# A change to a kernel

A Trainium2 kernel in Tile. Each change is traced through the code before it is run; then its result is given, and at the end why.

## The inputs

From the reference program:

~~~python
D_MODEL = 1024
BATCH = 1
SEQ = 1024
DEPTH = 1
MEM_TOKENS = 256
S5_WIDTH = D_MODEL // 4
S5_GROUP_CH = 16
S5_GROUPS = S5_WIDTH // S5_GROUP_CH
S5_STATE = 64
S5_MAX_RE = -1e-4
S5_DT_MIN = 1e-3
S5_DT_MAX = 1e-1
MLA_HEADS = 8
MLA_NOPE_DIM = 64
MLA_ROPE_DIM = 32
MLA_QK_DIM = MLA_NOPE_DIM + MLA_ROPE_DIM
MLA_V_DIM = 64
MLA_Q_RANK = D_MODEL // 4
MLA_KV_RANK = D_MODEL // 4
ROPE_THETA = 10000.0
Q_BLOCK = 128
XATTN_HEADS = 4
XATTN_HEAD_DIM = D_MODEL // XATTN_HEADS
MLP_HIDDEN = 4 * D_MODEL
LN_EPS = 1e-5
RMS_EPS = 1e-6
NEG_INF = -1e30
POS_OFFSET_MAX = 4096
DN_ALPHA = (2.0 * DEPTH) ** 0.25
DN_BETA = (8.0 * DEPTH) ** -0.25
IN_S5 = S5_WIDTH
IN_Q = MLA_Q_RANK
IN_KV = MLA_KV_RANK
IN_KR = MLA_ROPE_DIM
IN_GATE = 2 * D_MODEL
IN_WIDTH = IN_S5 + IN_Q + IN_KV + IN_KR + IN_GATE
kernel_name = "hybrid_s5_mla_gated_deepnorm_layer"
_first_inputs = setup_inputs
_narrow_inputs = setup_inputs
~~~

The reference program's inputs, by name, type and shape:

~~~text
x: float32 [1, 1024, 1024]
mem: float32 [1, 256, 1024]
positions: int32 [1, 1024]
ln_in_g: float32 [1024]
ln_in_b: float32 [1024]
w_in: float32 [1, 1024, 2848]
s5_lam_re: float32 [1, 16, 64]
s5_lam_im: float32 [1, 16, 64]
s5_log_dt: float32 [1, 16]
s5_b_re: float32 [1, 16, 64, 16]
s5_b_im: float32 [1, 16, 64, 16]
s5_c_re: float32 [1, 16, 16, 64]
s5_c_im: float32 [1, 16, 16, 64]
s5_d: float32 [1, 256]
w_glu: float32 [1, 256, 2048]
q_norm_g: float32 [1, 256]
w_uq: float32 [1, 256, 768]
kv_norm_g: float32 [1, 256]
w_ukv: float32 [1, 256, 1024]
w_oa: float32 [1, 512, 1024]
w_o: float32 [1, 1024, 1024]
ln1_g: float32 [1, 1024]
ln1_b: float32 [1, 1024]
w_xq: float32 [1, 1024, 1024]
w_xk: float32 [1, 1024, 1024]
w_xv: float32 [1, 1024, 1024]
w_xo: float32 [1, 1024, 1024]
ln2_g: float32 [1, 1024]
ln2_b: float32 [1, 1024]
w_up: float32 [1, 1024, 4096]
w_down: float32 [1, 4096, 1024]
ln3_g: float32 [1, 1024]
ln3_b: float32 [1, 1024]
~~~

## The kernel

This version passes the check below. Parts that the changes do not touch are left out, as marked.

~~~python
import math
from contextlib import ExitStack
import numpy as np
import concourse.bass as bass
import concourse.tile as tile
from concourse import mybir
F32 = mybir.dt.float32
FR = mybir.dt.float32r
BF = mybir.dt.bfloat16
I32 = mybir.dt.int32
AF = mybir.ActivationFunctionType
ALU = mybir.AluOpType
AX = mybir.AxisListType
T = 1024
D = 1024
NT = 8
G, PST, H = 16, 64, 16
ALPHA = 2.0 ** 0.25
LN_EPS = 1e-5
RMS_EPS = 1e-6
C_ID, C_DELTA, C_INV = 0, 128, 144
C_W = 160
S_LR, S_LI, S_DT, S_D, S_BR, S_BI, S_CR, S_CI = 0, 8, 16, 24, 40, 168, 296, 424
S_W = 552
V_LNIN, V_LN1, V_LN2, V_QG, V_KG = 0, 16, 32, 48, 50
V_W = 52
INV = (1.0, 0.5623413324356079, 0.3162277638912201, 0.17782793939113617, 0.10000000149011612, 0.05623413249850273,
# ... lines 28 to 31 left out
class ByK:
    def __init__(self, slots):
        self.s = slots
    def get(self, k, t0, n):
        return self.s[k][0][:, t0:t0 + n], self.s[k][1][:, t0:t0 + n]
class ByHalf:
    def __init__(self, halves):
        self.s = halves
    def get(self, k, t0, n):
        h, l = self.s[t0 // 512][k // 2]
        o = (k % 2) * 512 + t0 % 512
        return h[:, o:o + n], l[:, o:o + n]
class K:
    def __init__(self, tc, ctx, a):
        self.tc, self.nc, self.a = tc, tc.nc, a
        self.pool = ctx.enter_context(tc.tile_pool(name="sb", bufs=1))
        self.ps = ctx.enter_context(tc.tile_pool(name="ps", bufs=1, space=bass.MemoryType.PSUM))
        self.dr = ctx.enter_context(tc.tile_pool(name="dr", bufs=1, space=bass.MemoryType.DRAM))
        self.n = 0
    NB = {"a": 31, "w": 8, "raw": 2, "x": 8, "t": 4, "ps1": 4, "ps2": 2}
    def nm(self, s):
        self.n += 1
        return f"{s}{self.n}"
    def slot(self, tag="a"):
        return self.pool.tile([128, 1024], F32, tag=tag, bufs=self.NB[tag], name=self.nm("s" + tag))
    def half(self):
        return self.pool.tile([128, 512], F32, tag="t", bufs=self.NB["t"], name=self.nm("t"))
    def small(self, shape, dt=F32, tag=None, bufs=1):
        n = self.nm("c")
        return self.pool.tile(shape, dt, tag=tag or n, bufs=bufs, name=n)
    def bank(self):
        return self.ps.tile([128, 512], F32, tag="ps1", bufs=self.NB["ps1"], name=self.nm("b"))
    def bank2(self):
        return self.ps.tile([128, 1024], F32, tag="ps2", bufs=self.NB["ps2"], name=self.nm("bb"))
    def split_w(self, src, cols=1024, tag="w"):
        nc = self.nc
        if cols <= 512:
            z = self.slot(tag)
            hi, lo = z[:, 0:512], z[:, 512:1024]
        else:
            hi, lo = self.slot(tag), self.slot(tag)
        raw = self.slot("raw")
        nc.sync.dma_start(raw[:, :cols], src)
        nc.scalar.copy(hi[:, :cols].bitcast(FR), raw[:, :cols])
        nc.gpsimd.tensor_sub(lo[:, :cols].bitcast(FR), raw[:, :cols], hi[:, :cols])
        return hi, lo
    def mm3(self, out, A, B, start, stop):
        mm = self.nc.tensor.matmul
        mm(out, A[0].bitcast(FR), B[0].bitcast(FR), start=start, stop=False)
        mm(out, A[0].bitcast(FR), B[1].bitcast(FR), start=False, stop=False)
        mm(out, A[1].bitcast(FR), B[0].bitcast(FR), start=False, stop=stop)
    def rsqrt(self, v, n):
        nc = self.nc
        y = self.small([128, 8], tag="nwy", bufs=2)[:, :n]
        t = self.small([128, 8], tag="nwt", bufs=2)[:, :n]
        yi, vi = y.bitcast(I32), v.bitcast(I32)
        nc.vector.tensor_scalar(yi, vi, 1, None, op0=ALU.logical_shift_right)
        nc.vector.tensor_scalar(yi, yi, -1, 0x5F3759DF, op0=ALU.mult, op1=ALU.add)
        for _ in range(3):
            nc.vector.tensor_mul(t, y, y)
            nc.vector.scalar_tensor_tensor(t, t, -0.5, v, op0=ALU.mult, op1=ALU.mult)
            nc.vector.scalar_tensor_tensor(y, t, 1.5, y, op0=ALU.add, op1=ALU.mult)
        return y
    def ln_stats(self, tiles):
        nc = self.nc
        n = len(tiles)
        mv = self.small([128, 8, 2], tag="mv", bufs=2)
        for i, x in enumerate(tiles):
            st = self.small([128, 2, 6], tag="bst", bufs=4)
            nc.vector.bn_stats(st[:, 0, :], x[:, 0:512])
            nc.vector.bn_stats(st[:, 1, :], x[:, 512:1024])
            nc.vector.bn_aggr(mv[:, i, :], st)
        v = self.small([128, 8], tag="lnv", bufs=2)[:, :n]
        nc.vector.tensor_scalar(v, mv[:, :n, 1], LN_EPS, None, op0=ALU.add)
        y = self.rsqrt(v, n)
        for i, x in enumerate(tiles):
            nc.vector.tensor_scalar(x, x, mv[:, i, 0:1], y[:, i:i + 1], op0=ALU.subtract, op1=ALU.mult)
        return mv, y
    def to_feature(self, tiles, nk, scale, bias, dst):
        nc = self.nc
        for k in range(nk):
            b = self.bank()
            for j, x in enumerate(tiles):
                nc.tensor.transpose(b[:, j * 128:(j + 1) * 128], x[:, k * 128:(k + 1) * 128], self.ident)
            hi, lo = dst(k)
            t = self.half()
            for z in (hi.bitcast(FR), t):
                if bias is None:
                    nc.scalar.activation(z, b, AF.Copy, scale=scale[:, k:k + 1])
                else:
                    nc.scalar.activation(z, b, AF.Identity, scale=scale[:, k:k + 1], bias=bias[:, k:k + 1])
            (nc.gpsimd if k % 3 == 2 else nc.vector).tensor_sub(lo.bitcast(FR), t, hi)
    def ln_T(self, tiles, voff, dst):
        self.to_feature(tiles, 8, self.vec[:, voff:voff + 8], self.vec[:, voff + 8:voff + 16], dst)
    def ln_half(self, tiles, voff):
        sl = [(self.slot(), self.slot()) for _ in range(4)]
        def dst(k):
            o = (k % 2) * 512
            return sl[k // 2][0][:, o:o + 512], sl[k // 2][1][:, o:o + 512]
        self.ln_T(tiles, voff, dst)
        return sl
    def residual(self, tiles, i):
        nc = self.nc
        gb = []
        for j in range(2):
            t = self.slot("w")
            nc.sync.dma_start(t, self.a["lnrow"][2 * i + j:2 * i + j + 1, :].broadcast_to([128, 1024]))
            nc.scalar.mul(t, t, ALPHA)
            gb.append(t)
        for x in tiles:
            nc.vector.tensor_mul(x, x, gb[0])
            nc.gpsimd.tensor_add(x, x, gb[1])
    def ws_gemm(self, src, KT, rhs, halves, epi, W=None):
        hi, lo = W or self.split_w(src, KT * 128)
        for hf in halves:
            b = self.bank()
            for k in range(KT):
                w = (hi[:, k * 128:(k + 1) * 128], lo[:, k * 128:(k + 1) * 128])
                self.mm3(b, w, rhs(k, hf), k == 0, k == KT - 1)
            epi(hf, b)
    def accumulate(self, acc, lhs, wsrc, kps, whole=False):
        nc = self.nc
        def load(nh):
            return [self.split_w(wsrc[kp, nh].rearrange("p k n -> p (k n)")) for kp in kps]
        def one(t, nh, W):
            b = self.bank()
            for i, kp in enumerate(kps):
                for j in range(2):
                    w = (W[i][0][:, j * 512:(j + 1) * 512], W[i][1][:, j * 512:(j + 1) * 512])
                    self.mm3(b, lhs(2 * kp + j, t), w, i == 0 and j == 0, i == len(kps) - 1 and j == 1)
            v = acc[t][:, nh * 512:(nh + 1) * 512]
            nc.vector.tensor_add(v, b, v)
        if whole:
            W = [load(0), load(1)]
# ... lines 166 to 168 left out
        else:
            for nh in range(2):
                W = load(nh)
                for t in range(NT):
                    one(t, nh, W)
    def exp_small(self, x, n, tmp):
        nc = self.nc
        V = nc.vector
        k, r, p, e = tmp
        V.tensor_scalar(x, x, -175.0, 100.0, op0=ALU.max, op1=ALU.min)
        V.tensor_scalar(k, x, 1.4426950408889634, 12582912.0, op0=ALU.mult, op1=ALU.add)
        V.tensor_scalar(k, k, 12582912.0, None, op0=ALU.subtract)
# ... lines 181 to 187 left out
        V.tensor_scalar(p, p, 1.0, None, op0=ALU.add)
        V.tensor_scalar(e, k, 0.5, 12582912.0, op0=ALU.mult, op1=ALU.add)
        V.tensor_scalar(e, e, 12582912.0, None, op0=ALU.subtract)
# ... lines 191 to 197 left out
    def sincos(self, s, c, x, tmp):
        V = self.nc.vector
        q, p, m = tmp
        V.tensor_scalar(q, x, INV2PI, 12582912.0, op0=ALU.mult, op1=ALU.add)
        V.tensor_scalar(q, q, 12582912.0, None, op0=ALU.subtract)
        for c0 in PIO2:
            V.scalar_tensor_tensor(x, q, -c0, x, op0=ALU.mult, op1=ALU.add)
        V.tensor_scalar(m, q, 0.25, 12582912.0, op0=ALU.mult, op1=ALU.add)
        V.tensor_scalar(m, m, 12582912.0, None, op0=ALU.subtract)
# ... lines 207 to 213 left out
        V.scalar_tensor_tensor(s, p, 1.0, x, op0=ALU.add, op1=ALU.mult)
# ... lines 215 to 219 left out
        V.tensor_scalar(c, p, 1.0, None, op0=ALU.add)
        V.tensor_scalar(p, q, -1.0, None, op0=ALU.mult)
        V.tensor_tensor(p, p, q, op=ALU.max)
        V.tensor_scalar(m, p, -1.0, 2.0, op0=ALU.mult, op1=ALU.add)
        V.tensor_mul(q, q, m)
        V.tensor_scalar(m, m, 1.0, None, op0=ALU.subtract)
# ... lines 226 to 231 left out
    def cmul(self, E, or_, oi, ar, ai, br, bi, t):
        E.tensor_mul(or_, ar, br)
        E.tensor_mul(t, ai, bi)
        E.tensor_sub(or_, or_, t)
        E.tensor_mul(oi, ar, bi)
        E.tensor_mul(t, ai, br)
        E.tensor_add(oi, oi, t)
def body(tc, ctx, a, dbg=None):
    k_ = K(tc, ctx, a)
    nc = tc.nc
    V, A, PE, GP = nc.vector, nc.scalar, nc.tensor, nc.gpsimd
    cst = k_.small([128, C_W])
    nc.sync.dma_start(cst, a["cst"])
    X = []
    for t in range(4):
        x = k_.slot("x")
        nc.sync.dma_start(x, a["x"][t * 128:(t + 1) * 128, :])
        X.append(x)
    vec = k_.small([128, V_W])
    nc.sync.dma_start(vec, a["vec"])
    k_.vec = vec
    ident = cst[:, C_ID:C_ID + 128]
    k_.ident = ident
    cb = k_.small([128, 256], BF)
    nc.sync.dma_start(cb, a["cstb"])
    idb, maskb = cb[:, 0:128], cb[:, 128:256]
    h0 = ByK([(k_.slot(), k_.slot()) for _ in range(8)])
    mv0 = k_.small([128, 8])
    rs0 = k_.small([128, 8])
    Wc = []
    for hf in range(2):
        if hf == 1:
            X = []
            for t in range(4, 8):
                x = k_.slot("x")
                nc.sync.dma_start(x, a["x"][t * 128:(t + 1) * 128, :])
                X.append(x)
        mv, y = k_.ln_stats(X)
        V.tensor_copy(mv0[:, hf * 4:hf * 4 + 4], mv[:, 0:4, 0])
        V.tensor_copy(rs0[:, hf * 4:hf * 4 + 4], y)
        if hf == 0:
            for kp in range(4):
                Wc.append(k_.split_w(a["w_c"][kp].rearrange("p k n -> p (k n)")))
        k_.ln_T(X, V_LNIN, lambda k: h0.get(k, hf * 512, 512))
    Wu = []
    for i in range(3):
        n = 3 if i < 2 else 2
        Wu.append(k_.split_w(a["w_u"][:, 3 * i:3 * i + n, :].rearrange("p k n -> p (k n)"), n * 288))
    cT = ByK([(k_.slot(), k_.slot()) for _ in range(4)])
    def c_gemm(hf):
        ts_ = range(4)
        b2 = [k_.bank2(), k_.bank2()]
        bs = [b2[t // 2][:, (t % 2) * 512:(t % 2 + 1) * 512] for t in ts_]
        for k in range(8):
# ... lines 286 to 290 left out
        tl = [xs[t // 2][:, (t % 2) * 512:(t % 2 + 1) * 512] for t in ts_]
        sq = k_.small([128, 8], tag="rmss", bufs=2)
        for t in ts_:
            (V.tensor_copy if t % 2 else A.copy)(tl[t], bs[t])
        for t in ts_:
            junk = k_.half()
            for i in range(2):
                A.activation(junk[:, i * 256:(i + 1) * 256], tl[t][:, i * 256:(i + 1) * 256], AF.Square,
                             accum_out=sq[:, 2 * t + i:2 * t + i + 1])
        V.tensor_scalar(sq, sq, 1.0 / 256, RMS_EPS, op0=ALU.mult, op1=ALU.add)
        y = k_.rsqrt(sq, 8)
        for t in ts_:
            for i in range(2):
                z = tl[t][:, i * 256:(i + 1) * 256]
                V.tensor_scalar(z, z, y[:, 2 * t + i:2 * t + i + 1], None, op0=ALU.mult)
        return tl
    def c_T(hf, tl):
        k_.to_feature(tl, 4, vec[:, V_QG:V_QG + 4], None, lambda k: cT.get(k, hf * 512, 512))
# ... lines 309 to 316 left out
    for s in range(8):
# ... lines 318 to 320 left out
        for k in range(8):
            w = Wu[k // 3]
            c = (k % 3) * 288
            wv = (w[0][:, c:c + 288], w[1][:, c:c + 288])
            st = tuple(z.rearrange("p (c s) -> p s c", s=8)[:, s, :] for z in h0.get(k, 0, 1024))
            k_.mm3(b[:, 0:288], st, wv, k == 0, k == 7)
        for q in range(2):
            A.copy(Uc[q].rearrange("p (g s h) -> p g s h", s=8, h=16)[:, :, 7 - s, :],
# ... lines 329 to 333 left out
    def s5t(n):
        o = off[0]
        off[0] += 8 * n
        return s5[:, o:o + 8 * n].rearrange("p (a b) -> p a b", b=8)
    posi = k_.small([128, 16], I32)
    nc.sync.dma_start(posi, a["pos"])
    posf = k_.small([128, 16])
    V.tensor_copy(posf, posi)
    sc = k_.slot()
# ... lines 343 to 350 left out
    k_.exp_small(dt, 8, e4)
    V.tensor_scalar(lr, lr, -1e-4, None, op0=ALU.min)
    V.tensor_mul(ang[:, 256:264], li, dt)
    mag = sm[:, 4, :]
# ... lines 355 to 367 left out
    V.tensor_add(den, den, t8)
    V.reciprocal(den, den)
    V.tensor_scalar(nr, apr[:, 1, :], 1.0, None, op0=ALU.subtract)
    V.tensor_mul(fr, nr, lr)
# ... lines 372 to 382 left out
    def v3(off):
        return s5[:, off:off + 128].rearrange("p (g h) -> p g h", h=16)
    br, bi, cr, ci = v3(S_BR), v3(S_BI), v3(S_CR), v3(S_CI)
    bbt = tmp
# ... lines 387 to 392 left out
    def pw(z, lo):
        return z[:, lo:lo + 8, :].rearrange("p w g -> p g w").unsqueeze(3).broadcast_to([128, 8, 8, 16])
    def bh(z):
        return z.unsqueeze(2).broadcast_to([128, 8, 8, 16])
    g4r, g4i, o4r, o4i = w4(Gr), w4(Gi), w4(Or), w4(Oi)
    GP.tensor_mul(g4r, pw(apr, 0), bh(bbr))
    V.tensor_mul(t4, pw(api, 0), bh(bbi))
    V.tensor_sub(g4r, g4r, t4)
    GP.tensor_mul(g4i, pw(apr, 0), bh(bbi))
    V.tensor_mul(t4, pw(api, 0), bh(bbr))
    V.tensor_add(g4i, g4i, t4)
    GP.tensor_mul(o4r, pw(apr, 1), bh(cr))
    V.tensor_mul(t4, pw(api, 1), bh(ci))
    V.tensor_sub(o4r, o4r, t4)
    GP.tensor_mul(o4i, pw(apr, 1), bh(ci))
    V.tensor_mul(t4, pw(api, 1), bh(cr))
    V.scalar_tensor_tensor(o4i, o4i, -1.0, t4, op0=ALU.mult, op1=ALU.subtract)
    nci = bt_
    V.tensor_scalar(nci, ci, -1.0, None, op0=ALU.mult)
    d_ga = k_.dr.tile([8, 128, 1024], F32, name="d_ga")
    d_ms = k_.dr.tile([8, 128, 1024], F32, name="d_ms")
    r0_ = lambda k, hf: h0.get(k, hf * 512, 512)
    def ga_gemm(m):
        def epi(hf, b):
            t = k_.half()
            A.activation(t, b, AF.Sigmoid)
            nc.sync.dma_start(d_ga[m, :, hf * 512:(hf + 1) * 512], t)
        k_.ws_gemm(a["w_ga"][m].rearrange("p k n -> p (k n)"), 8, r0_, (0, 1), epi)
# ... lines 421 to 423 left out
    for (src_, dst_) in ((Gr, Gmr), (Gi, Gmi)):
        for q in range(2):
            b = k_.bank()
            for j in range(4):
                gp = 4 * q + j
                PE.transpose(b[:, j * 128:(j + 1) * 128], src_[:, gp * 128:(gp + 1) * 128], ident)
            A.copy(dst_[:, q * 512:(q + 1) * 512], b)
    kb = [k_.bank(), k_.bank()]
    for g in range(G):
        two, gp = g % 2, g // 2
        r0 = two * 64
        o = kb[two][:, gp * 16:(gp + 1) * 16]
        PE.matmul(o, Gr[r0:r0 + 64, gp * 128:(gp + 1) * 128], cr[r0:r0 + 64, gp, :], start=True, stop=False)
        PE.matmul(o, Gi[r0:r0 + 64, gp * 128:(gp + 1) * 128], nci[r0:r0 + 64, gp, :], start=False, stop=True)
    Ko = k_.half()
    dd = k_.half()
# ... lines 440 to 445 left out
    for z in Tt:
        GP.memset(z, 0.0)
    for t in range(8):
        n = 16 * (t + 1)
# ... lines 450 to 457 left out
    V.tensor_tensor(kta, kx, cs, op=ALU.mult)
    V.tensor_tensor(ktb, kx, sn, op=ALU.mult)
# ... lines 460 to 462 left out
    for q in range(2):
        b = k_.bank()
        for j in range(4):
            PE.transpose(b[0:96, j * 128:(j + 1) * 128], krs[:, 4 * q + j, :], ident)
        bv = b[64:96].rearrange("p (s c) -> p s c", s=4)
        hv, lv = (z.rearrange("p (c s) -> p s c", s=8)[64:96, 4 * q:4 * q + 4, :] for z in krT)
# ... lines 469 to 471 left out
    for q in range(4):
        b = k_.bank()
        for j in range(4):
            g = 4 * q + j
            PE.transpose(b[:, j * 128:(j + 1) * 128], Uc[g // 8][:, (g % 8) * 128:(g % 8 + 1) * 128], ident)
        A.copy(Ug[q // 2][:, (q % 2) * 512:(q % 2 + 1) * 512], b)
    ug = lambda g: Ug[g // 8][:, (g % 8) * 128:(g % 8 + 1) * 128]
    Xr, Xi = k_.slot("x"), k_.slot("x")
    for (Xs, Gm) in ((Xr, Gmr), (Xi, Gmi)):
        x3 = Xs.rearrange("p (g c) -> p g c", c=128)
        V.memset(x3[:, :, 0:1], 0.0)
        for q in range(2):
            b = k_.bank()
            for j in range(4):
                gp = 4 * q + j
                for two in range(2):
                    PE.matmul(b[two * 64:two * 64 + 64, j * 128:(j + 1) * 128],
                              Gm[:, gp * 128 + two * 64:gp * 128 + two * 64 + 64], ug(2 * gp + two), start=True, stop=True)
            A.copy(x3[:, 4 * q:4 * q + 4, 1:128], b.rearrange("p (g c) -> p g c", c=128)[:, :, 0:127])
    sct = [k_.slot("x"), k_.slot("x")]
    v4 = lambda z: z.rearrange("p (g b j) -> p g b j", b=16, j=8)
    xr4, xi4 = v4(Xr), v4(Xi)
    def cmac(dr, di, ar, ai, br_, bi_, ts, shape):
        V.tensor_tensor(ts[0], ar, br_, op=ALU.mult)
        V.tensor_tensor(ts[1], ai, bi_, op=ALU.mult)
        V.tensor_tensor(ts[2], ar, bi_, op=ALU.mult)
        V.tensor_tensor(ts[3], ai, br_, op=ALU.mult)
        V.tensor_sub(ts[0], ts[0], ts[1])
        V.tensor_add(ts[2], ts[2], ts[3])
        V.tensor_add(dr, dr, ts[0])
        V.tensor_add(di, di, ts[2])
    a8r, a8i = apr[:, 8, :], api[:, 8, :]
    ts = [sct[0][:, i * 128:(i + 1) * 128].rearrange("p (g b) -> p g b", b=16) for i in range(4)]
    e16 = lambda z: z.unsqueeze(2).broadcast_to([128, 8, 16])
    for j in range(1, 8):
        cmac(xr4[:, :, :, j], xi4[:, :, :, j], e16(a8r), e16(a8i), xr4[:, :, :, j - 1], xi4[:, :, :, j - 1], ts, None)
    pr = s5t(8)
    pi = s5t(8)
    V.tensor_copy(pr[:, 0, :], a8r)
    V.tensor_copy(pi[:, 0, :], a8i)
    tq = sct[0][:, 512:544].rearrange("p (a b) -> p a b", b=8)
    for n in (1, 2, 4):
        k_.cmul(V, pr[:, n:2 * n, :], pi[:, n:2 * n, :], pr[:, 0:n, :], pi[:, 0:n, :],
                pr[:, n - 1:n, :].broadcast_to([128, n, 8]), pi[:, n - 1:n, :].broadcast_to([128, n, 8]), tq[:, 0:n, :])
    sqr = s5t(4)
    sqi = s5t(4)
    V.tensor_copy(sqr[:, 0, :], pr[:, 7, :])
    V.tensor_copy(sqi[:, 0, :], pi[:, 7, :])
    for n in range(1, 4):
        k_.cmul(V, sqr[:, n, :], sqi[:, n, :], sqr[:, n - 1, :], sqi[:, n - 1, :], sqr[:, n - 1, :], sqi[:, n - 1, :], tq[:, 0, :])
    for n in range(4):
        d = 1 << n
        w = 16 - d
        ew = lambda z: z[:, n, :].unsqueeze(2).broadcast_to([128, 8, w])
        cmac(xr4[:, :, d:, 7], xi4[:, :, d:, 7], ew(sqr), ew(sqi), xr4[:, :, :w, 7], xi4[:, :, :w, 7],
             [z[:, :, 0:w] for z in ts], None)
    sh = [128, 8, 15, 7]
    eb = lambda z: z[:, :, 0:15, 7].unsqueeze(3).broadcast_to(sh)
    pb = lambda z: z[:, 0:7, :].rearrange("p w g -> p g w").unsqueeze(2).broadcast_to(sh)
    s4 = [v4(z)[:, :, 0:15, 0:7] for z in sct]
    for (X_, y1, y2, op) in ((xr4, xr4, xi4, ALU.subtract), (xi4, xi4, xr4, ALU.add)):
        V.tensor_tensor(s4[0], pb(pr), eb(y1), op=ALU.mult)
        GP.tensor_tensor(s4[1], pb(pi), eb(y2), op=ALU.mult)
        V.tensor_tensor(s4[0], s4[0], s4[1], op=op)
        V.tensor_add(X_[:, :, 1:, 0:7], X_[:, :, 1:, 0:7], s4[0])
    for m in range(3, 7):
        ga_gemm(m)
    Yt = [k_.slot("x"), k_.slot("x")]
    for q in range(2):
        for two in range(2):
            b = k_.bank()
            r0 = two * 64
            for j in range(4):
                gp = 4 * q + j
                g = 2 * gp + two
                o = b[:, j * 128:(j + 1) * 128]
                PE.matmul(o, ug(g), Tt[q].rearrange("p (t g h) -> p g t h", t=8, h=16)[:, g % 8], start=True, stop=False)
                PE.matmul(o, Xr[r0:r0 + 64, gp * 128:(gp + 1) * 128], Or[r0:r0 + 64, gp * 128:(gp + 1) * 128], start=False, stop=False)
                PE.matmul(o, Xi[r0:r0 + 64, gp * 128:(gp + 1) * 128], Oi[r0:r0 + 64, gp * 128:(gp + 1) * 128], start=False, stop=True)
            A.activation(Yt[q].rearrange("p (t j two h) -> p two j t h", t=8, two=2, h=16)[:, two],
                         b.rearrange("p (g t h) -> p g t h", t=8, h=16), AF.Gelu)
    ga_gemm(7)
    yT = ByK([(k_.slot(), k_.slot()) for _ in range(2)])
    for q in range(2):
        y4 = Yt[q].rearrange("p (t n) -> p t n", t=8)
        for z in range(2):
            b = k_.bank()
            for j in range(4):
                PE.transpose(b[:, j * 128:(j + 1) * 128], y4[:, 4 * z + j], ident)
            bv = b.rearrange("p (t c) -> p t c", t=4)
            hv, lv = (w.rearrange("p (c t) -> p t c", t=8)[:, 4 * z:4 * z + 4, :] for w in yT.s[q])
            A.copy(hv.bitcast(FR), bv)
            V.tensor_sub(lv.bitcast(FR), bv, hv)
    for m in range(8):
        Wg = k_.split_w(a["w_gs"][m].rearrange("p k n -> p (k n)"))
        Wl = k_.split_w(a["w_glu"][m], 512)
        for hf in range(2):
            st = {}
            k_.ws_gemm(None, 8, r0_, (hf,), lambda _, b: st.__setitem__("g", b), W=Wg)
            tg, tb = k_.half(), k_.half()
            A.activation(tg, st["g"], AF.Sigmoid)
            ry = lambda k, h_: yT.get(k, h_ * 512, 512)
            k_.ws_gemm(None, 2, ry, (hf,), lambda _, b: st.__setitem__("b", b), W=(Wl[0][:, 256:512], Wl[1][:, 256:512]))
            A.activation(tb, st["b"], AF.Sigmoid)
            k_.ws_gemm(None, 2, ry, (hf,), lambda _, b: st.__setitem__("a", b), W=(Wl[0][:, 0:256], Wl[1][:, 0:256]))
            V.tensor_mul(tb, st["a"], tb)
            GP.tensor_mul(tb, tb, tg)
            nc.sync.dma_start(d_ms[m, :, hf * 512:(hf + 1) * 512], tb)
    SC = 96 ** -0.5
    VV = [k_.slot() for _ in range(4)]
    Q = [[k_.slot() for _ in range(4)] for _ in range(2)]
    for z in (cos_t, sin_t):
        V.tensor_scalar(z[:, 0:128], z[:, 0:128], SC, None, op0=ALU.mult)
    def v_gemm(h4):
        Wv = k_.split_w(a["w_v"][h4], 512)
        for t in range(8):
            b = k_.bank()
            for k in range(2):
                k_.mm3(b[:, 0:256], cT.get(2 + k, t * 128, 128),
                       (Wv[0][:, k * 256:(k + 1) * 256], Wv[1][:, k * 256:(k + 1) * 256]), k == 0, k == 1)
            vv = VV[t // 2][:, (t % 2) * 512:(t % 2 + 1) * 512].rearrange("p (h z d) -> p h z d", h=4, z=2)
            bv = b[:, 0:256].rearrange("p (h d) -> p h d", h=4)
            A.copy(vv[:, :, 0, :].bitcast(FR), bv)
            V.tensor_sub(vv[:, :, 1, :].bitcast(FR), bv, vv[:, :, 0, :])
    def q_gemm(h4):
        Wq = k_.split_w(a["w_q"][h4], 768)
        for t in range(8):
            b = k_.bank()
            for k in range(2):
                k_.mm3(b[:, 0:384], cT.get(k, t * 128, 128),
                       (Wq[0][:, k * 384:(k + 1) * 384], Wq[1][:, k * 384:(k + 1) * 384]), k == 0, k == 1)
            qv = Q[h4][t // 2][:, (t % 2) * 384:(t % 2 + 1) * 384].rearrange("p (h d) -> p h d", h=4)
            bv = b[:, 0:384].rearrange("p (h d) -> p h d", h=4)
            A.mul(qv[:, :, 0:64], bv[:, :, 0:64], SC)
            shp = [128, 4, 2, 16]
            cs = cos_t[:, t * 16:(t + 1) * 16].unsqueeze(1).unsqueeze(1).broadcast_to(shp)
            sn = sin_t[:, t * 16:(t + 1) * 16].unsqueeze(1).unsqueeze(1).broadcast_to(shp)
            rt = k_.half()
            ta, tb = (rt[:, i * 128:(i + 1) * 128].rearrange("p (h a f) -> p h a f", h=4, a=2) for i in range(2))
            bx = bv[:, :, 64:96].rearrange("p h (a f) -> p h a f", a=2)
            V.tensor_tensor(ta, bx, cs, op=ALU.mult)
            V.tensor_tensor(tb, bx, sn, op=ALU.mult)
            V.tensor_sub(qv[:, :, 64:80], ta[:, :, 0, :], tb[:, :, 1, :])
            V.tensor_add(qv[:, :, 80:96], ta[:, :, 1, :], tb[:, :, 0, :])
    kT, qTs, oT, Ps = {}, {}, [], {}
    def k_gemm(pair):
        for p in range(2):
            kT[2 * pair + p] = (k_.slot(), k_.slot())
            for z in range(2):
                GP.tensor_scalar(kT[2 * pair + p][z][64:96, :].bitcast(FR), krT[z][64:96, :], 1.0, 1.0,
                                 op0=ALU.mult, op1=ALU.mult)
        def epik(hf, b):
            for p in range(2):
                hi, lo = (z[0:64, hf * 512:(hf + 1) * 512] for z in kT[2 * pair + p])
                src = b[p * 64:p * 64 + 64, :]
                A.copy(hi.bitcast(FR), src)
                V.tensor_sub(lo.bitcast(FR), src, hi)
        k_.ws_gemm(None, 2, lambda k, hf: cT.get(2 + k, hf * 512, 512), (0, 1), epik,
                   W=tuple(z[:, pair * 256:(pair + 1) * 256] for z in Wk))
    def q_prep(h):
        qTs[h] = (k_.slot(), k_.slot())
        for g in range(2):
            b = k_.bank()
            for j in range(4):
                t = 4 * g + j
                c = (t % 2) * 384 + (h % 4) * 96
                PE.transpose(b[0:96, j * 128:(j + 1) * 128], Q[h // 4][t // 2][:, c:c + 96], ident)
            hi, lo = (z[0:96, g * 512:(g + 1) * 512] for z in qTs[h])
            A.copy(hi.bitcast(FR), b[0:96, :])
            V.tensor_sub(lo.bitcast(FR), b[0:96, :], hi)
    def scores(h, g):
        P = Ps[h, g] = []
        for j in range(4):
            i = 4 * g + j
            nk = 128 * (i + 1)
            if g == 0:
                if j % 2 == 0:
                    s4 = k_.bank2()
                s2 = s4[:, (j % 2) * 512:(j % 2 + 1) * 512]
            else:
                s2 = k_.bank2()
            for n0 in range(0, nk, 512):
                n = min(512, nk - n0)
                qh, ql = (z[0:96, i * 128:(i + 1) * 128].bitcast(FR) for z in qTs[h])
                kh, kl = (z[0:96, n0:n0 + n].bitcast(FR) for z in kT[h])
                PE.matmul(s2[:, n0:n0 + n], qh, kh, start=True, stop=False)
                if n0 + n == nk:
                    PE.matmul(s2[:, nk - 128:nk], idb, maskb, start=False, stop=False)
                PE.matmul(s2[:, n0:n0 + n], qh, kl, start=False, stop=False)
                PE.matmul(s2[:, n0:n0 + n], ql, kh, start=False, stop=True)
            st = k_.small([128, 4], tag="sst", bufs=6)
            V.tensor_reduce(st[:, 1:2], s2[:, 0:nk], axis=AX.X, op=ALU.max, negate=True)
            pt = k_.slot("x")
            A.activation(pt[:, 0:nk], s2[:, 0:nk], AF.Exp, bias=st[:, 1:2], accum_out=st[:, 2:3])
            V.reciprocal(st[:, 3:4], st[:, 2:3])
            GP.tensor_scalar(pt[:, 0:nk], pt[:, 0:nk], st[:, 3:4], 1.0, op0=ALU.mult, op1=ALU.mult)
            P.append(pt)
            yield
    def values(h, g, tag):
        P = Ps.pop((h, g))
        p = h % 2
        if g == 0 and p == 0:
            oT.append((k_.slot(), k_.slot()))
        po = k_.bank()
        nkt = 4 * g + 4
        last = None
        for kt in [0] + list(range(max(1, 4 * g), nkt)) + list(range(1, 4 * g)):
            j0 = max(0, kt - 4 * g)
            c0 = j0 * 128
            b = k_.bank()
            for j in range(j0, 4):
                PE.transpose(b[:, j * 128:(j + 1) * 128], P[j][:, kt * 128:(kt + 1) * 128], ident)
            PT = k_.slot(tag)
            hi, lo = PT[:, c0:512], PT[:, 512 + c0:1024]
            A.copy(hi.bitcast(FR), b[:, c0:512])
            V.tensor_sub(lo.bitcast(FR), b[:, c0:512], hi)
            c = (kt % 2) * 512 + (h % 4) * 128
            v = VV[kt // 2][:, c:c + 128].bitcast(FR)
            PE.matmul(po[:, c0:512], v, hi.bitcast(FR), start=(kt == 0), stop=False)
            if kt == 0:
                last = (v, lo.bitcast(FR))
            else:
                PE.matmul(po[:, c0:512], v, lo.bitcast(FR), start=False, stop=False)
            yield
        PE.matmul(po, last[0], last[1], start=False, stop=True)
        t, o = k_.half(), k_.half()
        A.copy(t[0:64, :], po[64:128, :])
        rr = slice(p * 64, p * 64 + 64)
        V.tensor_add(o[rr, :], po[0:64, :], t[0:64, :])
        hi, lo = (z[rr, g * 512:(g + 1) * 512] for z in oT[-1])
        GP.tensor_scalar(hi.bitcast(FR), o[rr, :], 1.0, 1.0, op0=ALU.mult, op1=ALU.mult)
        GP.tensor_sub(lo.bitcast(FR), o[rr, :], hi)
    v_gemm(0)
    q_gemm(0)
    Wk = k_.split_w(a["w_k"])
    k_gemm(0)
    q_gemm(1)
    units = [(h, g) for h in range(8) for g in range(2)]
    def front(h, g):
        if g == 0:
            if h % 2 == 0 and h:
                k_gemm(h // 2)
            q_prep(h)
        return scores(h, g)
    def drain(*gens):
        gens = [x for x in gens if x]
        while gens:
            for x in list(gens):
                for _ in range(2 if len(gens) > 1 and x is gens[-1] else 1):
                    if next(x, "end") == "end" and x in gens:
                        gens.remove(x)
    drain(front(0, 0))
    for i, (h, g) in enumerate(units):
        nxt = front(*units[i + 1]) if i + 1 < len(units) else None
        if (h, g) == (4, 0):
            v_gemm(1)
        drain(nxt, values(h, g, "w" if i < len(units) - 3 else "a"))
        if i == len(units) - 4:
            d_g = k_.dr.tile([1, 16], F32, name="d_g")
            gate = nc.sync.dma_start(d_g, oT[-1][0][0:1, 0:16])
    oT = ByK(oT)
    ctx.enter_context(tc.issue_after(getattr(gate, "ins", gate)))
    mg = []
    for m in range(8):
        W = k_.split_w(a["w_oa"][m].rearrange("p k n -> p (k n)"), 512)
        ga, ms = k_.slot("w"), k_.slot("w")
        nc.sync.dma_start(ga, d_ga[m])
        nc.sync.dma_start(ms, d_ms[m])
        hi, lo = k_.slot(), k_.slot()
        def epi(hf, b):
            s_ = slice(hf * 512, (hf + 1) * 512)
            V.tensor_mul(ga[:, s_], b, ga[:, s_])
            GP.tensor_add(ga[:, s_], ga[:, s_], ms[:, s_])
            A.copy(hi[:, s_].bitcast(FR), ga[:, s_])
            V.tensor_sub(lo[:, s_].bitcast(FR), ga[:, s_], hi[:, s_])
        k_.ws_gemm(None, 4, lambda k, hf: oT.get(k, hf * 512, 512), (0, 1), epi, W=W)
        mg.append((hi, lo))
    mg = ByK(mg)
    R = []
    for t in range(8):
        x = k_.slot("x")
        nc.sync.dma_start(x, a["x"][t * 128:(t + 1) * 128, :])
        V.tensor_scalar(x, x, mv0[:, t:t + 1], rs0[:, t:t + 1], op0=ALU.subtract, op1=ALU.mult)
        R.append(x)
    k_.residual(R, 0)
    for kg in range(2):
        k_.accumulate(R, lambda k, t: mg.get(k, t * 128, 128), a["w_o"], [2 * kg, 2 * kg + 1])
    h1 = []
    for hf in range(2):
        k_.ln_stats(R[4 * hf:4 * hf + 4])
        h1.append(k_.ln_half(R[4 * hf:4 * hf + 4], V_LN1))
    h1 = ByHalf(h1)
    M = [k_.slot("w") for _ in range(2)]
    for i in range(2):
        nc.sync.dma_start(M[i], a["mem"][i * 128:(i + 1) * 128, :])
    mT = [(k_.slot(), k_.slot()) for _ in range(2)]
    for k2 in range(4):
        b = k_.bank()
        for j in range(2):
            for i in range(2):
                c = (2 * k2 + j) * 128
                PE.transpose(b[:, j * 256 + i * 128:j * 256 + (i + 1) * 128], M[i][:, c:c + 128], ident)
        hi, lo = (z[:, (k2 % 2) * 512:(k2 % 2 + 1) * 512] for z in mT[k2 // 2])
        A.copy(hi.bitcast(FR), b)
        V.tensor_sub(lo.bitcast(FR), b, hi)
    mk = lambda k: tuple(z[:, (k % 4) * 256:(k % 4 + 1) * 256] for z in mT[k // 4])
    xk = [(k_.slot(), k_.slot()) for _ in range(2)]
    for m in range(8):
        W = k_.split_w(a["w_xk"][m].rearrange("p k n -> p (k n)"))
        b = k_.bank()
        for k in range(8):
            k_.mm3(b[:, 0:256], tuple(z[:, k * 128:(k + 1) * 128] for z in W), mk(k), k == 0, k == 7)
        hi, lo = (z[:, (m % 4) * 256:(m % 4 + 1) * 256] for z in xk[m // 4])
        A.copy(hi.bitcast(FR), b[:, 0:256])
        V.tensor_sub(lo.bitcast(FR), b[:, 0:256], hi)
    xv = [(k_.slot(), k_.slot()) for _ in range(2)]
    for nh in range(2):
        bs = [k_.bank(), k_.bank()]
        for kp in range(4):
            W = k_.split_w(a["w_xv"][kp, nh].rearrange("p k n -> p (k n)"))
            for i in range(2):
                for j in range(2):
                    k = 2 * kp + j
                    k_.mm3(bs[i], tuple(z[:, i * 128:(i + 1) * 128] for z in mk(k)),
                           tuple(z[:, j * 512:(j + 1) * 512] for z in W), k == 0, k == 7)
        for i in range(2):
            hi, lo = (z[:, nh * 512:(nh + 1) * 512] for z in xv[i])
            A.copy(hi.bitcast(FR), bs[i])
            V.tensor_sub(lo.bitcast(FR), bs[i], hi)
    k_.residual(R, 1)
    def xq_gemm(hf, hd):
        sl = (k_.slot(), k_.slot())
        for d in range(2):
            def epi(_, b):
                hi, lo = (z[:, d * 512:(d + 1) * 512] for z in sl)
                A.copy(hi.bitcast(FR), b)
                V.tensor_sub(lo.bitcast(FR), b, hi)
            k_.ws_gemm(a["w_xq"][2 * hd + d].rearrange("p k n -> p (k n)"), 8,
                       lambda k, h_: h1.get(k, h_ * 512, 512), (hf,), epi)
        return sl
    XS = 256 ** -0.5
    def xscores(hd, q):
        P = k_.slot()
        for j2 in range(2):
            b = k_.bank2()
            for j in range(2):
                for d in range(2):
                    m = 2 * hd + d
# ... lines 820 to 822 left out
            bv = b.rearrange("p (j n) -> p j n", j=2)[:, :, 0:256]
            st = k_.small([128, 4, 2], tag="xst", bufs=4)
            V.tensor_reduce(st[:, 0, :], bv, axis=AX.X, op=ALU.max)
            V.tensor_scalar(st[:, 1, :], st[:, 0, :], -XS, None, op0=ALU.mult)
            for j in range(2):
                pv = P[:, (2 * j2 + j) * 256:(2 * j2 + j + 1) * 256]
                A.activation(pv, bv[:, j, :], AF.Exp, scale=XS, bias=st[:, 1, j:j + 1], accum_out=st[:, 2, j:j + 1])
            V.reciprocal(st[:, 3, :], st[:, 2, :])
            for j in range(2):
                pv = P[:, (2 * j2 + j) * 256:(2 * j2 + j + 1) * 256]
                GP.tensor_scalar(pv, pv, st[:, 3, j:j + 1], 1.0, op0=ALU.mult, op1=ALU.mult)
        return P
    def xvalues(hd, P):
        PT = []
        for kt in range(2):
            b = k_.bank()
            for j in range(4):
                PE.transpose(b[:, j * 128:(j + 1) * 128], P[:, j * 256 + kt * 128:j * 256 + (kt + 1) * 128], ident)
            z = k_.slot()
            A.copy(z[:, 0:512].bitcast(FR), b)
            V.tensor_sub(z[:, 512:1024].bitcast(FR), b, z[:, 0:512])
            PT.append((z[:, 0:512], z[:, 512:1024]))
        sl = (k_.slot(), k_.slot())
        for d in range(2):
# ... lines 847 to 852 left out
            V.tensor_sub(lo.bitcast(FR), b, hi)
        return sl
    xu = [(hf, hd) for hf in range(2) for hd in range(4)]
    xq = {(0, hd): xq_gemm(0, hd) for hd in range(4)}
    xq[1, 0] = xq_gemm(1, 0)
    ox = [[], []]
    nxt = xscores(0, xq.pop((0, 0)))
    for i, (hf, hd) in enumerate(xu):
        cur = nxt
        if hf == 0 and hd < 3:
            xq[1, hd + 1] = xq_gemm(1, hd + 1)
        if i + 1 < 8:
            nxt = xscores(xu[i + 1][1], xq.pop(xu[i + 1]))
        ox[hf].append(xvalues(hd, cur))
    ox = ByHalf(ox)
    for kg in range(2):
        k_.accumulate(R, lambda k, t: ox.get(k, t * 128, 128), a["w_xo"], [2 * kg, 2 * kg + 1])
    h2 = []
    for hf in range(2):
        k_.ln_stats(R[4 * hf:4 * hf + 4])
        h2.append(k_.ln_half(R[4 * hf:4 * hf + 4], V_LN2))
    h2 = ByHalf(h2)
    k_.residual(R, 2)
    for blk in range(8):
        act = [(k_.slot(), k_.slot()) for _ in range(4)]
        def up(m, W, halves):
            hi, lo = act[m % 4]
            def epi(hf, b):
                s_ = slice(hf * 512, (hf + 1) * 512)
                t = k_.half()
                A.activation(t, b, AF.Relu)
                V.tensor_mul(t, t, t)
                V.tensor_copy(hi[:, s_].bitcast(FR), t)
                GP.tensor_sub(lo[:, s_].bitcast(FR), t, hi[:, s_])
            k_.ws_gemm(None, 8, lambda k, hf: h2.get(k, hf * 512, 512), halves, epi, W=W)
        ms_ = range(4 * blk, 4 * blk + 4)
        src = lambda m: a["w_up"][m].rearrange("p k n -> p (k n)")
        if blk == 0:
            W = [k_.split_w(src(m)) for m in ms_]
            for hf in range(2):
                for m in ms_:
                    up(m, W[m % 4], (hf,))
        else:
            for m in ms_:
                up(m, k_.split_w(src(m)), (0, 1))
        av = ByK(act)
        k_.accumulate(R, lambda k, t: av.get(k % 4, t * 128, 128), a["w_dn"], [2 * blk, 2 * blk + 1], whole=blk == 7)
    gb = []
    for j in range(2):
        t = k_.slot("w")
        nc.sync.dma_start(t, a["lnrow"][6 + j:7 + j, :].broadcast_to([128, 1024]))
        gb.append(t)
    for t in range(8):
        k_.ln_stats(R[t:t + 1])
# ... lines 907 to 909 left out
def pack(inp):
# ... lines 911 to 930 left out
    def pg(v):
        return v.reshape(8, 2, 64).transpose(1, 2, 0).reshape(128, 8)
    def pgh(v):
        return v.reshape(8, 2, 64, 16).transpose(1, 2, 0, 3).reshape(128, 128)
    o["s5"] = c(np.concatenate([
        pg(f["s5_lam_re"][0]), pg(f["s5_lam_im"][0]), pg(np.repeat(f["s5_log_dt"][0][:, None], 64, 1)),
        np.tile(f["s5_d"][0].reshape(16, 16).T, (8, 1)),
        pgh(f["s5_b_re"][0]), pgh(f["s5_b_im"][0]),
        pgh(f["s5_c_re"][0].transpose(0, 2, 1)), pgh(f["s5_c_im"][0].transpose(0, 2, 1))], 1))
    def ws(w):
        kk, mm = w.shape
        return c(w.reshape(kk // 128, 128, mm // 128, 128).transpose(2, 1, 0, 3))
    def wm(w):
        kk = w.shape[0]
        return c(w.reshape(kk // 256, 2, 128, 2, 512).transpose(0, 3, 2, 1, 4))
    w = f["w_in"][0]
    o["w_c"] = c(w[:, 256:768].reshape(4, 2, 128, 512).transpose(0, 2, 1, 3))
# ... lines 948 to 953 left out
    o["w_k"] = c(kv[..., :64].reshape(2, 128, 4, 128).transpose(1, 2, 0, 3).reshape(128, 1024))
    o["w_v"] = c(kv[..., 64:].reshape(2, 128, 2, 256).transpose(2, 1, 0, 3).reshape(2, 128, 512))
    o["w_oa"], o["w_xq"], o["w_xk"], o["w_up"] = ws(f["w_oa"][0]), ws(f["w_xq"][0]), ws(f["w_xk"][0]), ws(f["w_up"][0])
    o["w_o"], o["w_xv"], o["w_xo"], o["w_dn"] = wm(f["w_o"][0]), wm(f["w_xv"][0]), wm(f["w_xo"][0]), wm(f["w_down"][0])
    return o
def kernel(**inputs):
    import concourse.bacc as _bacc
    from concourse.bass_utils import run_bass_kernel_spmd as _run
    nc = _bacc.Bacc("TRN2", target_bir_lowering=False, num_devices=1)
    packed = pack(inputs)
    arrays, aps = {}, {}
    for name, arr in packed.items():
        arrays[f"in_{name}_dram"] = arr
        aps[name] = nc.dram_tensor(f"in_{name}_dram", arr.shape, mybir.dt.from_np(arr.dtype), kind="ExternalInput").ap()
    out = nc.dram_tensor("out_0_dram", (T, D), F32, kind="ExternalOutput").ap()
# ... lines 969 to 972 left out
    r = _run(nc, [arrays], core_ids=[0])
    return r.results[0]["out_0_dram"].reshape(1, T, D)
~~~

## The check

Each version is built for the chip and then run in the instruction-level simulator with its race detector on. The run must end, and the outputs must be finite and agree with the reference within bounds. A version can fail by a data race, a semaphore race, a deadlock, NaN or inf, wrong values, a read of memory that it has not written, or a refusal by the build. The simulator fills memory that was never written with NaN and refuses most reads of bytes that still belong to an earlier tile. Tile gives a tile its slot at its first write; tiles of one tag take their slots in the order in which the code first writes them, while other ready work may be reordered; a deadlock over slots is found when the kernel is built.

## Change 1, to the kernel above

~~~diff
--- before.py
+++ after.py
@@ -639,33 +639,33 @@
             hi, lo = (z[0:96, g * 512:(g + 1) * 512] for z in qTs[h])
             A.copy(hi.bitcast(FR), b[0:96, :])
             V.tensor_sub(lo.bitcast(FR), b[0:96, :], hi)
-    def scores(h, g):
-        P = Ps[h, g] = []
-        for j in range(4):
-            i = 4 * g + j
-            nk = 128 * (i + 1)
-            if g == 0:
-                if j % 2 == 0:
-                    s4 = k_.bank2()
-                s2 = s4[:, (j % 2) * 512:(j % 2 + 1) * 512]
+    SORD = (0, 1, 4, 2, 5, 3)
+    def score_tile(h, i, s2, pt):
+        nk = 128 * (i + 1)
+        for n0 in range(0, nk, 512):
+            n = min(512, nk - n0)
+            qh, ql = (z[0:96, i * 128:(i + 1) * 128].bitcast(FR) for z in qTs[h])
+            kh, kl = (z[0:96, n0:n0 + n].bitcast(FR) for z in kT[h])
+            PE.matmul(s2[:, n0:n0 + n], qh, kh, start=True, stop=False)
+            if n0 + n == nk:
+                PE.matmul(s2[:, nk - 128:nk], idb, maskb, start=False, stop=False)
+            PE.matmul(s2[:, n0:n0 + n], qh, kl, start=False, stop=False)
+            PE.matmul(s2[:, n0:n0 + n], ql, kh, start=False, stop=True)
+        st = k_.small([128, 4], tag="sst", bufs=8)
+        V.tensor_reduce(st[:, 1:2], s2[:, 0:nk], axis=AX.X, op=ALU.max, negate=True)
+        A.activation(pt[:, 0:nk], s2[:, 0:nk], AF.Exp, bias=st[:, 1:2], accum_out=st[:, 2:3])
+        V.reciprocal(st[:, 3:4], st[:, 2:3])
+        GP.tensor_scalar(pt[:, 0:nk], pt[:, 0:nk], st[:, 3:4], 1.0, op0=ALU.mult, op1=ALU.mult)
+        Ps[h, i // 4].append(pt)
+    def scores(h):
+        Ps[h, 0], Ps[h, 1] = [], []
+        for step in SORD:
+            if step < 4:
+                score_tile(h, 4 + step, k_.bank2(), k_.slot("x"))
             else:
-                s2 = k_.bank2()
-            for n0 in range(0, nk, 512):
-                n = min(512, nk - n0)
-                qh, ql = (z[0:96, i * 128:(i + 1) * 128].bitcast(FR) for z in qTs[h])
-                kh, kl = (z[0:96, n0:n0 + n].bitcast(FR) for z in kT[h])
-                PE.matmul(s2[:, n0:n0 + n], qh, kh, start=True, stop=False)
-                if n0 + n == nk:
-                    PE.matmul(s2[:, nk - 128:nk], idb, maskb, start=False, stop=False)
-                PE.matmul(s2[:, n0:n0 + n], qh, kl, start=False, stop=False)
-                PE.matmul(s2[:, n0:n0 + n], ql, kh, start=False, stop=True)
-            st = k_.small([128, 4], tag="sst", bufs=6)
-            V.tensor_reduce(st[:, 1:2], s2[:, 0:nk], axis=AX.X, op=ALU.max, negate=True)
-            pt = k_.slot("x")
-            A.activation(pt[:, 0:nk], s2[:, 0:nk], AF.Exp, bias=st[:, 1:2], accum_out=st[:, 2:3])
-            V.reciprocal(st[:, 3:4], st[:, 2:3])
-            GP.tensor_scalar(pt[:, 0:nk], pt[:, 0:nk], st[:, 3:4], 1.0, op0=ALU.mult, op1=ALU.mult)
-            P.append(pt)
+                s2, pt = k_.bank2(), k_.slot("raw")
+                for j in range(2):
+                    score_tile(h, 2 * (step - 4) + j, s2[:, j * 512:(j + 1) * 512], pt[:, j * 512:(j + 1) * 512])
             yield
     def values(h, g, tag):
         P = Ps.pop((h, g))
@@ -706,13 +706,14 @@
     Wk = k_.split_w(a["w_k"])
     k_gemm(0)
     q_gemm(1)
-    units = [(h, g) for h in range(8) for g in range(2)]
-    def front(h, g):
-        if g == 0:
-            if h % 2 == 0 and h:
-                k_gemm(h // 2)
-            q_prep(h)
-        return scores(h, g)
+    def front(h):
+        if h % 2 == 0 and h:
+            k_gemm(h // 2)
+        q_prep(h)
+        return scores(h)
+    def both(h):
+        for g in range(2):
+            yield from values(h, g, "w" if h < 7 else "a")
     def drain(*gens):
         gens = [x for x in gens if x]
         while gens:
@@ -720,13 +721,13 @@
                 for _ in range(2 if len(gens) > 1 and x is gens[-1] else 1):
                     if next(x, "end") == "end" and x in gens:
                         gens.remove(x)
-    drain(front(0, 0))
-    for i, (h, g) in enumerate(units):
-        nxt = front(*units[i + 1]) if i + 1 < len(units) else None
-        if (h, g) == (4, 0):
+    drain(front(0))
+    for h in range(8):
+        nxt = front(h + 1) if h < 7 else None
+        if h == 4:
             v_gemm(1)
-        drain(nxt, values(h, g, "w" if i < len(units) - 3 else "a"))
-        if i == len(units) - 4:
+        drain(nxt, both(h))
+        if h == 6:
             d_g = k_.dr.tile([1, 16], F32, name="d_g")
             gate = nc.sync.dma_start(d_g, oT[-1][0][0:1, 0:16])
     oT = ByK(oT)
~~~

### Trace

1. The diff, hunk by hunk.
- Hunk 1: `scores(h, g)` becomes `score_tile(h, i, s2, pt)` plus `scores(h)`, which covers all eight query tiles in the order `SORD = (0, 1, 4, 2, 5, 3)`. Steps below 4 give tiles 4 to 7, each with one "ps2" tile and one "x" slot. Steps 4 and 5 give tile pairs (0,1) and (2,3), each pair with one "ps2" tile and one "raw" slot cut into halves. "sst" goes from 6 to 8 bufs.
- Hunk 2: `front(h)` works per head. `both(h)` chains `values(h, 0)` and `values(h, 1)`. The PT tag is "w" for h < 7.
- Hunk 3: the loop runs over h. `v_gemm(1)` is at h == 4, and the gate DMA is at h == 6.

2. Do the P lists hold the right tiles in the right order? SORD expands to tiles 4, 5, (0,1), 6, (2,3), 7. `Ps[h, i // 4].append(pt)` gives Ps[h,0] = tiles 0,1,2,3 and Ps[h,1] = tiles 4,5,6,7, both ascending. `values` indexes `P[j]` as query tile 4g+j, which agrees.

3. Do the half-width `pt` and `s2` views hold the data? For i = 3, nk = 512, so `pt[:, 0:512]` fills its half exactly. `values(h, 0)` reads `P[j][:, kt*128:(kt+1)*128]` with j ≥ kt and kt ≤ 3, which ends at column (kt+1)·128 ≤ nk of tile j. All of it is written by the Exp. Each half of a [128,1024] fp32 "ps2" tile is 2 KiB, one bank, so the two `start=True` groups of a pair clear different banks. Operands are unchanged in kind: ScalarE reads PSUM and writes SBUF, GpSimd touches only SBUF.

4. Slots of "x", `NB["x"] = 8`. Each head now takes four. Head h+1 is written while head h's four are still held, which makes eight. Head h+2 needs head h's slots, whose readers `values(h, 1)` are written in the iteration before. The count fits.

5. Slots of "raw", `NB["raw"] = 2`. Name head h's tiles A(h), holding tiles 0 and 1, and B(h), holding tiles 2 and 3. After `drain(front(0))`, A(0) and B(0) hold both slots. Their only readers are the transposes in `values(0, 0)`. A is read at kt = 0, 1 and B at kt = 0 to 3.

6. Iteration h = 0 by hand. `front(1)` has h odd, so it runs only `q_prep(1)`, with no raw tile. In `drain(nxt, both(0))` each round takes one step of scores and two of values, because `both` is `gens[-1]`.
- Round 1: scores tile 4 ("x"); values g0 kt 0, 1.
- Round 2: scores tile 5; values g0 kt 2, 3.
- Round 3: scores step 4 writes A(1); both A(0) and B(0) have had their last reads written.
- Round 4: tile 6. Round 5: B(1). Round 6: tile 7.
SORD places the raw writes after the reads, and this iteration is sound.

7. Iteration h = 1. `front(2)` calls `k_gemm(1)`. Does it take a raw slot? It passes `W=tuple(... for z in Wk)`, and `ws_gemm` has `hi, lo = W or self.split_w(...)`, so `split_w` is not called. The same holds for `k_gemm(2)` and `k_gemm(3)`. Iterations 1 to 3 repeat step 6.

8. Iteration h = 4. On entry A(4) and B(4) hold both raw slots. `v_gemm(1)` is written before `drain(nxt, both(4))` and starts with `Wv = k_.split_w(a["w_v"][h4], 512)`, which has `raw = self.slot("raw")` and `nc.sync.dma_start(raw[:, :cols], src)`. This is a third raw tile, call it R. Its first write waits until A(4) or B(4) is released. The passing code had no P tile in "raw", so this wait is new.

9. What does the release of A(4) need? It needs the transposes of `values(4, 0)` at kt = 0 and kt = 1. A transpose does not read VV, so could reordering of ready work run those ahead of `v_gemm(1)`? Each transpose writes `b = k_.bank()`, tag "ps1". Tiles of one tag are first written in code order. The ps1 order in this iteration is: two banks of `q_prep(5)`, then the eight banks of `v_gemm(1)`, then the banks of `values(4, 0)`. So the first bank of `values(4, 0)` cannot be written before the eight banks of `v_gemm(1)` are.

10. What does the first bank of `v_gemm(1)` need? Its first write is `k_.mm3(b[:, 0:256], cT.get(2 + k, ...), (Wv[0]..., Wv[1]...))`. `Wv[0]` is written by `nc.scalar.copy(hi[:, :cols].bitcast(FR), raw[:, :cols])`, which reads R after its DMA.

11. The chain closes on itself. The DMA into R waits for A(4) or B(4). Both wait for transposes into ps1 banks of `values(4, 0)`. Those banks come after the banks of `v_gemm(1)` in tag order. Those banks wait for Wv, which waits for the DMA into R. Free ps1 slots do not help, since the order binds, not the count.

12. Is there an exit by loading R earlier, before A(4) and B(4) take the slots? The code writes A(4) and B(4) in iteration 3, before R, and all three share the tag "raw". R is therefore first written after both, and by then both slots are occupied. B(4) offers no other route: its reads at kt = 0 go into the same first bank as those of A(4). A second link exists through tag "w": the PT tiles of `values(4, 0)` follow Wv's slot in order. Every schedule meets this cycle.

13. The overwrite of VV. `v_gemm(1)` rewrites the same VV tiles. `both(3)` is fully written in iteration 3, so heads 0 to 3 read the old values, and head 4 reads after the rewrite. The placement is correct for the data.

14. The output tiles. `oT.append` runs at g == 0 and p == 0, and `both` finishes g = 0 and g = 1 of head h before head h+1, so `oT[-1]` is the right pair. At h == 6 the gate reads `oT[-1][0][0:1, 0:16]`, partition 0, written by `values(6, 0)` with p = 0. Those bytes exist at that point.

15. Space and "a" slots. "sst" grows by two small tiles, a negligible amount. `front(h+1)` now allocates kT and qTs half a head earlier, which raises pressure on the 31 "a" slots. The full live count depends on lines left out and is not formed here. PSUM stays at four ps1 banks and two 2-bank ps2 tiles, eight banks.

16. Weighing. Indices, shapes, banks and the gate check out. The one certain fault is the slot cycle at h = 4 among "raw" and "ps1". A deadlock over slots is found when the kernel is built, so it is met before any simulated access. The possible "a" pressure would fall in the same class. The forecast is a deadlock reported at build time.

Verdict before the run: it deadlocks (chance of passing: 4 in 100).

### Result

The version deadlocked.

~~~text
DeadlockException: Deadlock detected!
Tile sraw718_4316 (needed by I-4317, InstDMACopy from kernel.py::74) is waiting for a slot of tag 'raw' of pool 'sb' (bufs=2); all of that tag's slots are held by sraw679_4144, sraw697_4222.
Tile bb762_4534 (needed by I-4536, InstMatmult from kernel.py::649) is waiting for a slot of tag 'ps2' of pool 'ps' (bufs=2); all of that tag's slots are held by bb744_4456, bb755_4503.
If the tiles on a line above must be live at the same time, raise bufs= for their tag or give some of them another tag.
  line 971, in kernel: with tile.TileContext(nc) as tc:
~~~

## Trying a fix

Steps 8 to 12 found this fault: sraw718_4316 is R, the staging tile of `v_gemm(1)`, and sraw679_4144 and sraw697_4222 are A(4) and B(4), the two holders of tag 'raw' (bufs=2). The 'ps2' line, bb762_4534 behind bb744_4456 and bb755_4503, is likely its consequence. R needs staging outside 'raw'.

~~~diff
--- before.py
+++ after.py
@@ -64,5 +64,5 @@
     def bank2(self):
         return self.ps.tile([128, 1024], F32, tag="ps2", bufs=self.NB["ps2"], name=self.nm("bb"))
-    def split_w(self, src, cols=1024, tag="w"):
+    def split_w(self, src, cols=1024, tag="w", stage=None):
         nc = self.nc
         if cols <= 512:
@@ -71,5 +71,5 @@
         else:
             hi, lo = self.slot(tag), self.slot(tag)
-        raw = self.slot("raw")
+        raw = self.slot("raw") if stage is None else stage
         nc.sync.dma_start(raw[:, :cols], src)
         nc.scalar.copy(hi[:, :cols].bitcast(FR), raw[:, :cols])
@@ -584,5 +584,5 @@
         V.tensor_scalar(z[:, 0:128], z[:, 0:128], SC, None, op0=ALU.mult)
     def v_gemm(h4):
-        Wv = k_.split_w(a["w_v"][h4], 512)
+        Wv = k_.split_w(a["w_v"][h4], 512, stage=k_.half())
         for t in range(8):
             b = k_.bank()
~~~

The 512 staged columns fit a `half()` tile exactly. Earlier "t" tiles end in work written before `v_gemm(1)`, so its load no longer waits for A(4) or B(4), and the later raw tiles wait only for earlier transposes. No space is added. The remaining risk is a second deadlock: the 'ps2' line may have a cause of its own, and the live count of "a" rests partly on left-out lines. The repeated pattern of heads 0 to 3 speaks against that. Chance of passing: 83 in 100.

The patched version passed the check.

The run confirms that the raw cycle is gone, and the 'ps2' wait went with it; the patched version was not run on a chip. The patch cures the fault for the check and keeps the whole change. Both `v_gemm` calls now borrow one of four "t" tiles. "R needs staging outside 'raw'" is too strong: a load written before the first P tile would break this cycle as well. The "a" doubt rested on left-out lines.

## Why change 1 failed

The check's rule decides the case: tiles of one tag are first written in code order, so the transposes that free head 4's raw tiles follow the eight banks of `v_gemm(1)`, whose matmuls need `Wv`. In the original kernel the same `split_w` call was safe because P tiles used "x" only, so each raw tile was freed by its own copy and subtract.

On a chip. The build stops while the instructions are being ordered, so no program exists and nothing reaches a chip.

The trace in hindsight. Steps 8 to 11 decided it: the third raw tile inside `v_gemm(1)`, the ps1 order behind its eight banks, and `Wv` waiting on that DMA. The trace did not foresee the ps2 line. Step 15 left the "a" count open because of left-out lines. The patched version keeps the earlier `front(h + 1)` and builds, so 31 "a" slots suffice. It also keeps four "x" slots per head, which agrees with step 4. The second link of step 12, PT tiles ordered after Wv's "w" slot, still stands in the patched version and is harmless there, because the load no longer waits for a P tile.

To carry over. When a change puts long-lived tiles into a small staging tag such as "raw" (bufs=2), list every other allocation of that tag written between their first write and last read. Check whether the holders' readers come, by another tag's write order or by a data dependence, after work that needs the new slot.
